# A change to a kernel

A Trainium2 kernel in Tile. Each change is traced through the code before it is run; then its result is given, and at the end why.

## The inputs

From the reference program:

~~~python
D_MODEL = 1024
BATCH = 1
SEQ = 512
DEPTH = 2
N_MIXERS = 2
N_A = (DEPTH + 1) // 2
N_B = DEPTH // 2
N_SUB = 3
D_FF = 2816
FFN_RES = 0.5
EPS = 1e-6
MLA_HEADS = 16
Q_LORA = 384
KV_LORA = 256
QK_NOPE = 64
QK_ROPE = 32
V_HEAD = 64
ROPE_THETA = 10000.0
Q_BLOCK = 128
DIL_GROUPS = ((128, 1), (512, 4), (2048, 16))
N_GROUPS = 3
DIL_HEADS = 16
DIL_HEAD_DIM = 64
DIL_BLOCK = 128
DIL_WIDTH = DIL_HEADS * DIL_HEAD_DIM
N_BUCKETS = 32
MAX_DISTANCE = 2048
kernel_name = "hybrid_mla_dilated_macaron"
_drawn_inputs = setup_inputs
def setup_inputs(seed: int = 0) -> dict:
    key = jax.random.key(seed)
    ks = jax.random.split(key, 20)
    D = D_MODEL
    nrm = lambda k, shape, fan: jax.random.normal(k, shape, jnp.float32) * fan ** -0.5
    return {
        "x": jax.random.normal(ks[0], (BATCH, SEQ, D), jnp.float32),
        "c": jax.random.normal(ks[1], (BATCH, D), jnp.float32),
        "norm_pre": 1.0 + 0.05 * jax.random.normal(ks[2], (DEPTH, N_SUB, D), jnp.float32),
        "norm_post": 1.0 + 0.05 * jax.random.normal(ks[3], (DEPTH, N_SUB, D), jnp.float32),
        "w_mod": nrm(ks[4], (DEPTH, D, N_SUB * 3 * D), D) * 0.5,
        "b_mod": 0.02 * jax.random.normal(ks[5], (DEPTH, N_SUB * 3 * D), jnp.float32),
        "ffn_w_gate": nrm(ks[6], (DEPTH, 2, D, D_FF), D),
        "ffn_w_up": nrm(ks[7], (DEPTH, 2, D, D_FF), D),
        "ffn_w_down": nrm(ks[8], (DEPTH, 2, D_FF, D), D_FF),
        "mla_w_in": nrm(ks[9], (N_A, D, Q_LORA + KV_LORA + QK_ROPE), D),
        "mla_q_norm": 1.0 + 0.05 * jax.random.normal(ks[10], (N_A, Q_LORA), jnp.float32),
        "mla_w_q_up": nrm(ks[11], (N_A, Q_LORA, MLA_HEADS * (QK_NOPE + QK_ROPE)), Q_LORA),
        "mla_kv_norm": 1.0 + 0.05 * jax.random.normal(ks[12], (N_A, KV_LORA), jnp.float32),
        "mla_w_kv_up": nrm(ks[13], (N_A, KV_LORA, MLA_HEADS * (QK_NOPE + V_HEAD)), KV_LORA),
        "mla_w_o": nrm(ks[14], (N_A, MLA_HEADS * V_HEAD, D), MLA_HEADS * V_HEAD),
        "dil_w_in": nrm(ks[15], (N_B, D, N_GROUPS * 3 * DIL_WIDTH), D),
        "dil_w_o": nrm(ks[16], (N_B, DIL_WIDTH, D), DIL_WIDTH),
        "rel_bias": 0.5 * jax.random.normal(ks[17], (N_BUCKETS, N_GROUPS * DIL_HEADS), jnp.float32),
    }
def setup_inputs(seed=0):
    import zlib
    import numpy as np
    out = dict(_drawn_inputs(seed))
    spreads = {}
    factors = {'mla_q_norm': 8.0, 'mla_kv_norm': 3.641}
    for name, (base, spread) in spreads.items():
        noise = np.random.default_rng([zlib.crc32(name.encode()), seed]).standard_normal(out[name].shape)
        drawn = base * np.exp(spread * noise) if base else spread * noise
        out[name] = __import__('jax').numpy.asarray(drawn.astype(out[name].dtype))
    for name, factor in factors.items():
        out[name] = (out[name] * factor).astype(out[name].dtype)
    return out
~~~

## The kernel

This version passes the check below. Parts that the changes do not touch are left out, as marked.

~~~python
from contextlib import ExitStack
import concourse.bass as bass
import concourse.tile as tile
from concourse import mybir
from concourse.masks import make_identity
F32 = mybir.dt.float32
F32R = mybir.dt.float32r
AF = mybir.ActivationFunctionType
ALU = mybir.AluOpType
PSUM = bass.MemoryType.PSUM
PE, ACT, DVE, SP = (getattr(mybir.EngineType, n) for n in ("PE", "Activation", "DVE", "SP"))
P = 128
SEQ = 512
D = 1024
KT = D // P
D_FF = 2816
FT = D_FF // P
GROUPS = ((0, 5), (5, 6), (11, 5), (16, 6))
EPS = 1e-6
PART = 3
# ... lines 21 to 23 left out
SLOTS = 6
KQ = 2
UB = 4
SB = 4
HOT = 400
HEAD = 3
# ... lines 30 to 36 stand in the diff
    return ap.bitcast(F32)
class Halves:
    def __init__(self, parts):
        self.parts = [x.rearrange("p (k c) -> p k c", c=P) for x in parts]
    def __getitem__(self, at):
        rows, k, cols = at
        return self.parts[k // 4][rows, k % 4, cols]
class Sliced:
    def __init__(self, t, src):
        self.t, self.src = t, src
        self.raw = t.ring.tile([P, CH], F32, tag="raw", name="raw", bufs=RAW)
        self.out = [[t.s(F32R), t.s(F32R)] for _ in range(2)]
    def at(self, j):
        return slice(j * SEQ, (j + 1) * SEQ)
    def fetch(self, j):
        self.t.nc.sync.dma_start(self.raw[:, self.at(j)], self.src[:, self.at(j)])
    def top(self, j):
        self.t.nc.scalar.activation(self.out[0][j], self.raw[:, self.at(j)], AF.Copy)
    def low(self, j):
        hi, lo = self.out
        self.t.nc.vector.tensor_tensor(lo[j], self.raw[:, self.at(j)], f(hi[j]), ALU.subtract)
    def parts(self):
        return [Halves(x) for x in self.out]
class Trunk:
    def __init__(self, ctx, tc, a):
        self.ctx, self.tc, self.nc, self.a = ctx, tc, tc.nc, a
        nc = tc.nc
        self.cp = ctx.enter_context(tc.tile_pool(name="const", bufs=1))
        self.ring = ctx.enter_context(tc.tile_pool(name="ring", bufs=SLOTS))
        self.sl = ctx.enter_context(tc.tile_pool(name="sl", bufs=SLICES))
        self.tmp = ctx.enter_context(tc.tile_pool(name="tmp", bufs=2))
        self.ps = ctx.enter_context(tc.tile_pool(name="ps", bufs=4, space=PSUM))
        self.dram = ctx.enter_context(tc.tile_pool(name="dr", bufs=1, space=bass.MemoryType.DRAM))
# ... lines 70 to 76 stand in the diff
        self.gpre = small[:, 144:192].rearrange("p (l n k) -> p l n k", l=2, n=3)
        self.gpost = small[:, 192:240].rearrange("p (l n k) -> p l n k", l=2, n=3)
        self.glat = small[:, 240:245]
        self.ident = self.cp.tile([P, P], F32, name="ident")
        make_identity(nc, self.ident)
        self.ones = self.cp.tile([P, 1], F32, name="ones")
        nc.vector.memset(self.ones, 1.0)
        self.mhalf = self.cp.tile([P, 4], F32, name="mhalf")
        nc.vector.memset(self.mhalf, -0.5)
# ... lines 86 to 91 stand in the diff
        return self.sl.tile([P, SEQ], dtype, tag="s", name="s")
    def t(self, tag, bufs=2):
        return self.tmp.tile([P, SEQ], F32, tag=tag, name=tag, bufs=bufs)
    def load(self, src):
        n = src.shape[-1]
        raw = self.ring.tile([P, CH], F32, tag="raw", name="raw", bufs=RAW)[:, :n]
        self.nc.sync.dma_start(raw, src)
        return raw
    def weights(self, src, flat=False):
        raw = self.load(src)
        n = src.shape[-1]
        hi = self.ring.tile([P, CH], F32R, tag="whi", name="whi")[:, :n]
        lo = self.ring.tile([P, CH], F32R, tag="wlo", name="wlo")[:, :n]
        self.nc.scalar.activation(hi, raw, AF.Copy)
        for r in (slice(0, n // 2), slice(n // 2, n)):
            self.nc.vector.tensor_tensor(lo[:, r], raw[:, r], f(hi[:, r]), ALU.subtract)
        return [t if flat else t.rearrange("p (k c) -> p k c", c=P) for t in (hi, lo)]
# ... lines 109 to 115 left out
    def mm3(self, out, w, m, first, last):
        mm = self.nc.tensor.matmul
        mm(out, w[0], m[0], start=first, stop=False)
        mm(out, w[0], m[1], start=False, stop=False)
        mm(out, w[1], m[0], start=False, stop=last)
        self.count(out.shape[-1] // HT)
    def after(self, n, step):
        self.due.append([n, step])
# ... lines 124 to 131 left out
    def mod_dot(self, raw):
        nc = self.nc
        t = self.tmp.tile([P, 2], F32, tag="mt", name="mt", bufs=4)
        nc.vector.tensor_tensor_reduce(
            raw, raw, self.cs, 1.0, 0.0, ALU.mult, ALU.add, accum_out=t[:, 0:1]
# ... lines 137 to 169 left out
    def mod_out(self, l, n, k, t, total):
        nc = self.nc
        sub, kind = divmod(n, 3)
# ... lines 173 to 191 left out
        for _ in range(n):
# ... lines 193 to 198 left out
        while (sub.l, sub.i) not in self.rows:
# ... lines 200 to 206 left out
    def sums(self, srcs, n, st=None, last=True):
        st, first = st or self.bank("aux"), not st
# ... lines 209 to 219 left out
    def root(self, st, n, width):
        nc = self.nc
        nb = n // P
        with self.tc.high_priority(offset=2 * HOT):
            v = self.tmp.tile([P, 4], F32, tag="ms", name="ms")[:, :nb]
            nc.vector.tensor_scalar(v, st[:, :nb], 1.0 / width, EPS, ALU.mult, ALU.add)
# ... lines 226 to 228 left out
    def spread(self, r, n):
        rb = self.bank("aux")
# ... lines 231 to 243 left out
    def new_h(self):
        self.h = [[self.s(F32R) for k in range(KT)] for p in range(2)]
    def scale(self, sub, k):
        return [m[:, sub.l, sub.i, k : k + 1] for m in (self.A, self.S)]
    def modulate(self, sub, k, lo, hi, src, spare=False):
# ... lines 249 to 252 left out
        if spare:
            nc.scalar.activation(hh, src, AF.Identity, bias=b, scale=a)
            nc.scalar.activation(u, src, AF.Identity, bias=b, scale=a)
            nc.gpsimd.tensor_tensor(hl, u, f(hh), ALU.subtract)
        else:
            nc.vector.tensor_scalar(u, src, a, b, ALU.mult, ALU.add)
            nc.scalar.activation(hh, u, AF.Copy)
            nc.vector.tensor_tensor(hl, u, f(hh), ALU.subtract)
    def square(self, src, junk, total):
        self.nc.scalar.activation(junk, src, AF.Square, scale=D**-0.5, accum_out=total)
    def scale_of(self, ss):
        nc = self.nc
        with self.tc.high_priority(offset=2 * HOT):
            v = self.tmp.tile([P, 2], F32, tag="mv", name="mv", bufs=4)
            nc.vector.scalar_tensor_tensor(v[:, 0:1], ss[:, 0:1], EPS, ss[:, 1:2], ALU.add, ALU.add)
            nc.gpsimd.tensor_tensor(v[:, 1:2], v[:, 0:1], self.mhalf[:, 0:1], ALU.pow)
        return v[:, 1:2]
# ... lines 270 to 276 stand in the diff
            self.square(x[d], out[d], ss[:, d : d + 1])
        r = self.scale_of(ss)
        self.nc.scalar.activation(out[0], x[0], AF.Copy, scale=r)
        self.nc.vector.tensor_scalar(out[1], x[1], r, None, ALU.mult)
    def start(self, sub):
# ... lines 282 to 287 left out
        def fold(k):
            for m in mods:
                self.mod_halves(*m, k, raws.pop((m, k)))
        def feed(us, ks):
# ... lines 292 to 298 stand in the diff
            self.square(x[0], t[0], ss[:, 0:1])
            if last:
                nc.vector.tensor_tensor_reduce(
                    t[1], x[1], x[1], 1.0 / D, 0.0, ALU.mult, ALU.add, accum_out=ss[:, 1:2]
# ... lines 303 to 306 left out
            if last:
                for m, dot in zip(mods, dots):
                    self.mod_sum(*m, 0, dot)
            nc.vector.tensor_scalar(t[0], x[0], r, None, ALU.mult)
            if last:
                nc.scalar.activation(t[1], x[1], AF.Copy, scale=r)
            else:
                nc.vector.tensor_scalar(t[1], x[1], r, None, ALU.mult)
            for k in range(KT):
# ... lines 316 to 318 left out
        def keep(k):
            src, xt[k] = xt[k], self.s()
            nc.scalar.activation(xt[k], src, AF.Copy)
        self.first = sub
        row = self.tmp.tile([P, D], F32, tag="gb", name="gb", bufs=1)[0:1]
# ... lines 324 to 327 left out
        raw.append(self.load(self.a["w_mod"][*mods[1], 0]))
# ... lines 329 to 335 left out
        cb = [self.bank("aux") for d in range(2)]
        one = self.s()[0:1, :P]
        nc.vector.memset(one, 1.0)
        for d in range(2):
            nc.tensor.matmul(cb[d], one, row[:, d * SEQ :][:, :SEQ], start=True, stop=True)
        xt = [self.bank("mm" if k < 4 else "aux") for k in range(KT)]
# ... lines 342 to 366 left out
        for n, kind in sorted([(n, 1) for n in range(1, START)] + [(n, 0) for n in range(1, KT)]):
# ... lines 368 to 380 left out
            self.modulate(sub, n, 0, SEQ, xt[n], n in (3, 5, 7))
            ks.append(n)
            feed(units, (n,))
        for u in units:
            sub.gate_up_out(u, 0, SEQ, banks[u])
    def new_y(self):
        self.y = [[self.s(), self.s()] for _ in range(TT)]
    def y_part(self, i, d, b, first, busy=False):
        nc = self.nc
        with self.tc.high_priority(offset=HOT):
            y = self.y[i][d]
            if not first:
                nc.vector.tensor_tensor(y, b, y, ALU.add)
            elif busy:
                nc.vector.tensor_copy(y, b)
            else:
                nc.scalar.activation(y, b, AF.Copy)
    def y_done(self, i, d):
        with self.tc.high_priority(offset=HOT):
            if d == 0:
                self.ss = self.pair()
            y = self.y[i][d]
            self.square(y, self.t("sq", SB), self.ss[:, d : d + 1])
            self.nc.vector.tensor_tensor(y, y, self.gb[:, d * SEQ : (d + 1) * SEQ], ALU.mult)
    def transition(self, sub, nxt):
        for u in (sub, nxt):
            if u:
                self.settle(u)
        if nxt:
            self.new_h()
        for i in range(TT):
            sub.tail(i)
            self.tile_done(nxt, i)
            if nxt and i % 2:
                self.after(TURN, lambda i=i: self.turn(nxt, i - 1))
            if nxt and i == 1:
                nxt.prepare()
        if nxt:
            for lo in (0, HT):
                for u in range(nxt.heads):
                    nxt.head(u, lo, lo + HT)
        self.count(4 * TURN if not nxt or not nxt.late else 0)
    def tile_done(self, nxt, i):
        nc = self.nc
# ... lines 425 to 436 stand in the diff
            b = self.bank("aux")
            for k in (2 * q, 2 * q + 1):
                for e in range(2):
                    self.nc.tensor.transpose(
                        b[:, k % 2 * HT + e * P :][:, :P],
                        self.y[i + e][k // 4][:, k % 4 * P :][:, :P],
                        self.ident,
                    )
            for k in (2 * q, 2 * q + 1):
# ... lines 446 to 451 stand in the diff
        self.w, self.wd = {}, {}
        self.g = {}
    def group(self, ft):
        return max(q for q, (at, n) in enumerate(GROUPS) if at <= ft)
    def gate_up_load(self, ft, sliced=False):
        t = self.t
        make = t.weights_sliced if sliced else t.weights
# ... lines 459 to 461 left out
    def gate_up_mm(self, ft, lo, hi, banks, ks):
# ... lines 463 to 465 left out
        for k in ks:
            for g in range(2):
                t.mm3(
# ... lines 469 to 472 left out
                    k == KT - 1,
                )
    def gate_up_out(self, ft, lo, hi, banks):
# ... lines 476 to 480 left out
        if j == len(self.g[q][0]):
            for x in self.g[q]:
                x.append(t.s(F32R))
# ... lines 484 to 488 left out
        nc.vector.tensor_tensor(v, s, banks[1], ALU.mult)
        nc.scalar.activation(ghi, v, AF.Copy)
        eng = nc.gpsimd if n < SEQ and ft < HEAD else nc.vector
        eng.tensor_tensor(glo, v, f(ghi), ALU.subtract)
    def head(self, ft, lo, hi):
        banks = [self.t.bank()[:, : hi - lo] for g in range(2)]
        self.gate_up_mm(ft, lo, hi, banks, range(KT))
# ... lines 496 to 506 left out
    def down(self, q, i):
        t = self.t
        at, m = GROUPS[q]
# ... lines 510 to 526 left out
    def rest(self):
        t = self.t
        last = len(GROUPS) - 1
        for q, (at, n) in enumerate(GROUPS):
# ... lines 531 to 537 left out
class Pipe:
# ... lines 539 to 543 left out
    def step(self):
# ... lines 545 to 552 left out
class Mixer:
# ... lines 554 to 557 left out
    def out_weights(self, j):
        t = self.t
        if j not in self.wo:
            self.wo[j] = t.weights(t.a[self.w_o][j], flat=True)
    def products(self, b, i, d, js):
        t = self.t
        for j in js:
            self.out_weights(j)
            t.mm3(
                b,
                [x[j][:, i * P : (i + 1) * P] for x in self.o],
                [x[:, d * SEQ : (d + 1) * SEQ] for x in self.wo[j]],
                j in (0, PART),
                j in (PART - 1, KT - 1),
            )
    def part(self, n):
        i, d = divmod(n, 2)
        b = self.t.bank()
        self.products(b, i, d, range(PART))
        self.t.y_part(i, d, b, True, self.busy)
    def tail(self, i):
        t = self.t
        b = [None, None]
        for d in range(2):
            b[d] = t.bank()
            self.products(b[d], i, d, range(PART, KT - (i == 0)))
# ... lines 584 to 586 left out
        if i == 0:
            for d in range(2):
                self.products(b[d], i, d, (KT - 1,))
                t.y_part(i, d, b[d], False)
                t.y_done(i, d)
    def put_o(self, src):
        t, nc = self.t, self.t.nc
        hi, lo = t.s(F32R), t.s(F32R)
        nc.scalar.activation(hi, src, AF.Copy)
        nc.vector.tensor_tensor(lo, src, f(hi), ALU.subtract)
        self.o[0].append(hi)
# ... lines 598 to 603 stand in the diff
    def head(self, u, lo, hi):
        t, nc = self.t, self.t.nc
        n = hi - lo
        if lo == 0:
            if u == 0:
                self.lat, self.sq = {}, {}
                self.latn = {}
                self.cos, self.sin, self.mask = [t.s() for _ in range(3)]
                for q, x in enumerate((self.cos, self.sin, self.mask)):
                    nc.sync.dma_start(x, t.a["mla_tab"][q])
            if u not in self.w:
                self.w[u] = t.weights(t.a["mla_in"][u])
            self.lat[u] = t.s()
        b = t.bank()[:, :n]
        for k in range(KT):
            t.mm3(
                b, [x[:, k, :] for x in self.w[u]], [x[k][:, lo:hi] for x in t.h], k == 0, k == KT - 1
            )
        lat = self.lat[u][:, lo:hi]
        if u == 2:
            t1, t2 = t.t("u", UB)[:, :n], t.t("u", UB)[:, :n]
            r, s = slice(64, 96), slice(96, 128)
            nc.vector.tensor_tensor(t1[r], b[r], self.cos[r, lo:hi], ALU.mult)
            nc.vector.tensor_tensor(t2[r], b[s], self.sin[s, lo:hi], ALU.mult)
            nc.vector.tensor_tensor(lat[r], t1[r], t2[r], ALU.add)
            return
        nc.scalar.activation(lat, b, AF.Copy)
        self.sq[u, lo] = t.sq(lat, n)
        for us, at in (((0, 1), 0), ((3, 4, 5), 2)):
            if u == us[-1]:
                self.norm(us, at, lo, hi)
    def prepare(self):
        self.w = {u: self.t.weights_sliced(self.t.a["mla_in"][u]) for u in range(2)}
    def norm(self, us, at, lo, hi):
# ... lines 638 to 642 left out
        def apply(r):
            rb = t.spread(r, n)
            for j, u in enumerate(us):
                if lo == 0:
                    self.latn[u] = [t.s(F32R) for _ in range(2)]
# ... lines 648 to 661 left out
    def value(self, j, e):
        t = self.t
        if not self.wv:
            self.wv += [t.weights(t.a["mla_v"][k], flat=True) for k in range(2)]
        b = t.bank()
        for k in range(2):
            ls = [x[:, j * P : (j + 1) * P] for x in self.latn[k]]
            t.mm3(b, ls, [x[:, e * SEQ : (e + 1) * SEQ] for x in self.wv[k]], k == 0, k == 1)
        self.v[j, e] = t.s()
        t.nc.scalar.activation(self.v[j, e], b, AF.Copy)
# ... lines 672 to 676 left out
    def key(self, g, p):
# ... lines 678 to 732 left out
    def attend(self, c, i, pipe):
# ... lines 734 to 757 left out
        def turn(i):
            n = (i + 1) * P
            tag = "gg" if i % 2 else "silu"
            ps = [t.bank("aux")]
            ys = [t.t(tag)]
            if i < 2:
                ps.append(ps[0][:, n:])
                ys.append(ys[0][:, n:])
            else:
                ps.append(t.bank("aux"))
                ys.append(t.t(tag))
            for e in range(2):
                for j in range(i + 1):
                    r = slice(j * P, (j + 1) * P)
                    nc.tensor.transpose(ps[e][:, r], box[i][e][:, r], t.ident)
            if i < 2:
                nc.vector.tensor_copy(ys[0][:, : 2 * n], ps[0][:, : 2 * n])
            else:
                nc.scalar.activation(ys[0][:, :n], ps[0][:, :n], AF.Copy)
                nc.vector.tensor_copy(ys[1][:, :n], ps[1][:, :n])
            box[i] = ys
        def weigh(i):
            if i == 0:
                box["o"] = t.bank("aux")
            elif i % 2:
                for q in (i - 1, i):
                    products(q)
            if i == 3:
                self.put_o(box["o"])
# ... lines 787 to 798 left out
        pipe.push(i, score, turn, weigh)
    def rest(self):
# ... lines 801 to 803 left out
        self.key(0, 0)
        self.value(0, 0)
        self.value(1, 0)
        self.key(0, 1)
# ... lines 808 to 810 left out
        self.value(2, 0)
# ... lines 812 to 818 left out
        for ns in ((3, 4, 5), (6, 7)):
            pipe.step()
            for n in ns:
                self.part(n)
# ... lines 823 to 828 stand in the diff
    BLOCKS = (
        (0, ((0, 384, 128, 0), (1, 256, 256, 0))),
        (0, ((2, 128, 256, 0), (3, 0, 256, 0))),
        (1, tuple((j, j * P, P, 256) for j in range(4))),
        (2, tuple((j, j * P, P, 384) for j in range(4))),
    )
    def tables(self):
        t, nc = self.t, self.t.nc
        self.tv = t.dram.tile([3, 16, 384], F32, name="tv")
        hot = [t.s() for _ in range(3)]
# ... lines 839 to 841 left out
        for g in range(3):
            nc.sync.dma_start(hot[g][0:33, 0:384], t.a["dil_hot"][g])
            b = t.bank("aux")
# ... lines 845 to 850 left out
    def bias_of(self, h):
# ... lines 852 to 854 left out
        def put(dst, g, cols):
            v = self.tv[g, h]
            rows = dst.shape[0]
            src = bass.AP(tensor=v.tensor, offset=v.offset, ap=[[1, rows], [1, cols]])
            nc.sync.dma_start(dst, src)
# ... lines 860 to 865 left out
    def order(ap, g):
        if g == 0:
            return ap
        if g == 1:
            return ap.rearrange("p (l r) -> p r l", r=4)
        return ap.rearrange("p (l a j) -> p j a l", a=4, j=4)
    @staticmethod
    def back(ap):
        step, n = ap.ap[-1]
        return bass.AP(
            tensor=ap.tensor, offset=ap.offset + step * (n - 1), ap=[*ap.ap[:-1], [-step, n]]
        )
    @staticmethod
    def split(ap, g):
        if g == 0:
            return ap
# ... lines 882 to 888 stand in the diff
            self.pairs = {}
            self.later = None
        self.tile(0, self.ORDER[u], lo, hi)
    def prepare(self):
        t = self.t
        self.wt = {(0, u): t.weights_sliced(t.a["dil_in"][0, u]) for u in self.ORDER[:2]}
    def tile(self, p, u, lo, hi):
        t, nc = self.t, self.t.nc
        g, kind = divmod(u, 3)
        n = hi - lo
        if lo == 0:
            if (p, u) not in self.wt:
                self.wt[p, u] = t.weights(t.a["dil_in"][p, u])
            self.qkv[p, u] = t.s()
        w = self.wt[p, u]
        b = t.bank()[:, :n]
        for k in range(KT):
            t.mm3(b, [x[:, k, :] for x in w], [x[k][:, lo:hi] for x in t.h], k == 0, k == KT - 1)
        dst = self.qkv[p, u]
        runs = (SEQ, P, 32)[g]
        part = runs * n // SEQ
        at = runs * lo // SEQ
        if kind:
            at = runs - at - part
        for q in range(1 if g < 2 else 4):
            if g == 0:
                out, src = dst[:, at : at + part], b
            elif g == 1:
                out = dst.rearrange("p (r l) -> p r l", r=4)[:, :, at : at + part]
                src = self.order(b, 1)
            else:
                out = self.split(dst, 2)[:, q, :, at : at + part]
                src = self.order(b, 2)[:, q]
            if kind:
                src = self.back(src)
            nc.scalar.activation(out, src, AF.Copy)
        turn, self.later = self.later, None
        if turn:
            turn()
        if kind == 2:
            def turn():
                x = t.bank("aux")
                for j in range(4):
                    r = slice(j * P, (j + 1) * P)
                    nc.tensor.transpose(x[:, r], dst[:, r], t.ident)
                v = self.qkv[p, u] = t.s()
                nc.vector.tensor_copy(v, x)
            self.later = turn
    def scores(self, p, u, tag="mm"):
        t, nc = self.t, self.t.nc
        if u == 0:
            self.pairs.pop(p - 2, None)
            self.pairs[p] = {
                "bias": self.bias.pop(p),
                "m": t.tmp.tile([P, 3, 4, 2], F32, tag="dm", name="dm", bufs=2),
                "z": t.tmp.tile([P, 3, 4, 2], F32, tag="dz", name="dz", bufs=2),
                "y": {},
            }
        pair = self.pairs[p]
        g, blocks = self.BLOCKS[u]
        q, k = self.qkv[p, 3 * g], self.qkv[p, 3 * g + 1]
        s = [t.bank(tag) for _ in range(2)]
        y = [t.t("sq", SB) if u < 2 else t.t("u", UB) for _ in range(2)]
        at = 0
        for i, k0, n, b0 in blocks:
            for e in range(2):
                rows = slice(64 * e, 64 * e + 64)
                nc.tensor.matmul(
                    s[e][:, at : at + n],
                    q[rows, i * P : (i + 1) * P],
                    k[rows, k0 : k0 + n],
                    start=True,
                    stop=True,
                )
            at += n
        for e in range(2):
            pair["y"][u, e] = y[e]
            at = 0
            for i, k0, n, b0 in blocks:
                c = slice(at, at + n)
                nc.vector.tensor_tensor_reduce(
                    y[e][:, c],
                    s[e][:, c],
                    pair["bias"][e][:, b0 : b0 + n],
                    -0.125,
                    3e38,
                    ALU.add,
                    ALU.min,
                    accum_out=pair["m"][:, g, i, e : e + 1],
                )
                at += n
        if u == 3:
            self.tops_out(pair)
    def biases(self, p):
        self.bias[p] = [self.bias_of(2 * p + e) for e in range(2)]
    def natural(self, dram, src):
        nc = self.t.nc
        nc.sync.dma_start(dram[0].rearrange("(j p) v -> p j v", p=P), src[:, 0])
        for a in range(4):
            nc.sync.dma_start(
                dram[1].rearrange("(l a j) v -> a l j v", a=4, j=4)[a], src[32 * a : 32 * a + 32, 2]
            )
    def tops_out(self, pair):
        t = self.t
        m0 = t.dram.tile([2, SEQ, 2], F32, tag="m0", name="m0", bufs=2)
        self.natural(m0, pair["m"])
        x = pair["x"] = t.tmp.tile([P, 2, 4, 2], F32, tag="x4", name="x4", bufs=2)
        t.nc.sync.dma_start(x, m0.rearrange("g (p r) v -> p g r v", r=4))
    def tops(self, pair):
        t, nc = self.t, self.t.nc
        m, x = pair["m"], pair["x"]
        t0 = t.dram.tile([SEQ, 2], F32, tag="t0", name="t0", bufs=2)
        top = t.tmp.tile([P, 3, 4, 2], F32, tag="y4", name="y4", bufs=2)
# ... lines 1002 to 1009 left out
        pair["top"] = top
    def exps(self, p, us):
        nc = self.t.nc
        pair = self.pairs[p]
        for u in us:
            g, blocks = self.BLOCKS[u]
            for e in range(2):
                y = pair["y"][u, e]
                at = 0
                for i, k0, n, b0 in blocks:
                    c = y[:, at : at + n]
                    one = slice(e, e + 1)
                    nc.scalar.activation(
                        c,
                        c,
                        AF.Exp,
                        bias=pair["top"][:, g, i, one],
                        scale=-1.0,
                        accum_out=pair["z"][:, g, i, one],
                    )
                    at += n
    def norm(self, pair):
        t, nc = self.t, self.t.nc
        z = pair["z"]
        z0 = t.dram.tile([2, SEQ, 2], F32, tag="z0", name="z0", bufs=2)
        self.natural(z0, z)
        x = pair["x"] = t.tmp.tile([P, 2, 4, 2], F32, tag="x4", name="x4", bufs=2)
        nc.sync.dma_start(x, z0.rearrange("g (p r) v -> p g r v", r=4))
    def norm_out(self, pair):
        t, nc = self.t, self.t.nc
        x, z = pair["x"], pair["z"]
        d0 = t.dram.tile([2, SEQ], F32, tag="d0", name="d0", bufs=2)
        d = t.tmp.tile([P, 2, 4], F32, tag="w4", name="w4", bufs=2)
        dr = d.rearrange("p e r -> p r e")
        nc.vector.tensor_tensor(dr, x[:, 0], x[:, 1], ALU.add)
        nc.vector.tensor_tensor(dr, dr, z[:, 1], ALU.add)
        nc.vector.reciprocal(d, d)
        nc.sync.dma_start(d0.rearrange("e (p r) -> p e r", r=4), d)
        r = pair["r"] = t.s()
        for e in range(2):
            nc.sync.dma_start(r[64 * e : 64 * e + 64], d0[e : e + 1].broadcast_to([64, SEQ]))
    TURNS = (
# ... lines 1052 to 1056 left out
    def turn(self, p, step):
        self.turn_down(p, step, self.turn_up(p, step))
    def turn_up(self, p, step):
        t, nc = self.t, self.t.nc
        pieces = self.TURNS[step][2]
        y = self.pairs[p]["y"]
        b = [t.bank("aux") for e in range(2)] if pieces else []
        for e, x in enumerate(b):
            for c, (u, j) in enumerate(pieces):
                nc.tensor.transpose(
                    x[:, c * P : (c + 1) * P], y[u, e][:, j * P : (j + 1) * P], t.ident
                )
        return b
# ... lines 1070 to 1076 stand in the diff
                nc.vector.tensor_copy(x[:, :n], b[e][:, :n])
            else:
                nc.vector.transpose(x, self.pairs[p]["y"][3, e])
    def weigh(self, p, step, first=0, last=3):
        t, nc = self.t, self.t.nc
        g, _, _, products = self.TURNS[step]
# ... lines 1083 to 1089 stand in the diff
                out, rhs = pair["acc"][rows], pair[step][e][:, c0 : c0 + n]
                if g == 0:
                    out = out[:, at : at + n]
                elif g == 1:
                    out = self.order(out, 1)[:, at]
                else:
                    out = self.order(out, 2)[:, at]
# ... lines 1097 to 1150 stand in the diff
        t = self.t
        t.gates(self)
        self.of = []
# ... lines 1154 to 1191 stand in the diff
            for n in range(6):
                self.part(n)
            for n, step in enumerate(order):
                self.turn(7, step)
                if n:
                    self.weigh(7, order[n - 1], order[0], order[-1])
                if n in (0, 1):
# ... lines 1199 to 1204 stand in the diff
        t = Trunk(ctx, tc, a)
        subs = [{"ffn": Ffn, "mla": Mla, "dil": Dil}[kind](t, l, i) for kind, l, i in plan]
        first = subs[0]
        t.todo = [
            (s.l, 3 * s.i + n, k)
            for s in subs
            for n in ((2,) if s is first else range(3))
            for k in range(KT)
        ]
        with tc.manual_schedule(engines={SP}):
            t.start(first)
        for s, nxt in zip(subs, subs[1:] + [None]):
            s.rest()
            t.transition(s, nxt)
# ... lines 1219 to 1224 left out
def layout(i):
    import numpy as np
    c = np.ascontiguousarray
    g = {k: np.asarray(v) for k, v in i.items()}
    out = {}
    out["x"] = c(g["x"][0].reshape(TT, P, D))
    def cols(v):
        return v.reshape(-1, P).T
# ... lines 1233 to 1239 left out
    out["w_mod"] = c(g["w_mod"].transpose(0, 2, 1).reshape(2, 9, KT, P, D))
    gu = np.stack([g["ffn_w_gate"], g["ffn_w_up"]], axis=2)
    out["w_gu"] = c(gu.reshape(2, 2, 2, KT, P, FT, P).transpose(0, 1, 5, 2, 4, 3, 6)).reshape(
        2, 2, FT, 2, P, CH
    )
    out["w_down"] = c(g["ffn_w_down"].reshape(2, 2, FT, P, D))
# ... lines 1246 to 1249 left out
    def tiles(w):
        k, n = w.shape[0] // P, w.shape[1] // P
        return c(w.reshape(k, P, n, P).transpose(2, 1, 0, 3)).reshape(n, P, k * P)
    out["mla_in"] = tiles(w)
    kv = g["mla_w_kv_up"][0].reshape(256, 16, 128)
    q = g["mla_w_q_up"][0].reshape(384, 16, 96)
    kn = tiles(kv[:, :, :64].reshape(256, 1024)).reshape(4, 2, P, 256)
    qn = tiles(q[:, :, :64].reshape(384, 1024)).reshape(4, 2, P, 384)
    qr = tiles(q[:, :, 64:].reshape(384, 512))
    out["mla_qk0"] = c(np.concatenate([kn[:, 0], kn[:, 1], qr], axis=2))
    out["mla_qk1"] = c(np.concatenate([qn[:, 0], qn[:, 1]], axis=2))
    out["mla_v"] = c(kv[:, :, 64:].reshape(2, P, 1024))
    out["mla_o"] = c(g["mla_w_o"][0].reshape(KT, P, D))
    ang = np.arange(SEQ, dtype=np.float32)[None, :] * (
# ... lines 1264 to 1266 left out
    cos = np.tile(np.cos(ang), (8, 1))
    sin = np.tile(np.concatenate([-np.sin(ang), np.sin(ang)]), (4, 1))
    mask = np.zeros((P, SEQ))
    mask[:, SEQ - P :] = np.where(np.arange(P)[None, :] <= np.arange(P)[:, None], 0.0, -1e30)
# ... lines 1271 to 1276 stand in the diff
    hot[:, 32, :] = -1e30
    for q, (dil, top, most) in enumerate(((1, 127, 128), (4, 127, 127), (16, 31, 31))):
        for rel in range(most + 1):
            hot[q, bucket(rel * dil), top + rel] = 8.0
# ... lines 1281 to 1284 left out
def kernel(**inputs):
    import numpy as np
    import concourse.bacc as bacc
    from concourse.bass_utils import run_bass_kernel_spmd
    arrays = layout(inputs)
    nc = bacc.Bacc("TRN2", target_bir_lowering=False, num_devices=1)
    a = {
        n: nc.dram_tensor(n, v.shape, mybir.dt.from_np(v.dtype), kind="ExternalInput").ap()
        for n, v in arrays.items()
    }
    a["out"] = nc.dram_tensor("out", (TT, P, D), F32, kind="ExternalOutput").ap()
# ... lines 1296 to 1299 left out
    return np.ascontiguousarray(o.reshape(1, SEQ, D))
~~~

## The check

Each version is built for the chip and then run in the instruction-level simulator with its race detector on. The run must end, and the outputs must be finite and agree with the reference within bounds. A version can fail by a data race, a semaphore race, a deadlock, NaN or inf, wrong values, a read of memory that it has not written, or a refusal by the build. The simulator fills memory that was never written with NaN and refuses most reads of bytes that still belong to an earlier tile. Tile gives a tile its slot at its first write; tiles of one tag take their slots in the order in which the code first writes them, while other ready work may be reordered; a deadlock over slots is found when the kernel is built.

## Change 1, to the kernel above

~~~diff
--- before.py
+++ after.py
@@ -30,7 +30,6 @@
 SPARE = (2, 3)
 TURN = 26
 START = 4
-LEAD = 5
 HT = SEQ // 2
 TT = SEQ // P
 def f(ap):
@@ -70,7 +69,9 @@
         self.due = []
         self.todo = []
         self.rows = {}
-        self.x = self.cp.tile([P, TT, D], F32, name="x")
+        self.parked = {}
+        self.xp = ctx.enter_context(tc.tile_pool(name="xp", bufs=TT))
+        self.x = [self.wide() for i in range(TT)]
         self.cs = self.cp.tile([P, D], F32, name="cs")
         self.small = small = self.cp.tile([P, 144 + 48 + 48 + 5], F32, name="small")
         self.bmod = small[:, 0:144].rearrange("p (l n k) -> p l n k", l=2, n=9)
@@ -86,6 +87,8 @@
         self.A = self.cp.tile([P, 2, 3, KT], F32, name="mA")
         self.S = self.cp.tile([P, 2, 3, KT], F32, name="mS")
         self.G = self.cp.tile([P, 2, 3, KT], F32, name="mG")
+    def wide(self):
+        return self.xp.tile([P, D], F32, tag="x", name="x")
     def bank(self, tag="mm"):
         return self.ps.tile([P, SEQ], F32, tag=tag, name=tag)
     def s(self, dtype=F32):
@@ -270,7 +273,7 @@
     def pair(self):
         return self.tmp.tile([P, 2], F32, tag="ss", name="ss", bufs=6)
     def halves(self, i):
-        return [self.x[:, i, d * SEQ : (d + 1) * SEQ] for d in range(2)]
+        return [self.x[i][:, d * SEQ : (d + 1) * SEQ] for d in range(2)]
     def normal(self, i, out):
         ss, x = self.pair(), self.halves(i)
         for d in range(2):
@@ -292,7 +295,7 @@
             for u in us:
                 sub.gate_up_mm(u, 0, SEQ, banks[u], ks)
         def stream(i):
-            nc.sync.dma_start(self.x[:, i], self.a["x"][i])
+            nc.sync.dma_start(self.x[i], self.a["x"][i])
         def rise(i):
             t, ss, x = [self.s(), self.s()], self.pair(), self.halves(i)
             last = i == TT - 1
@@ -425,12 +428,20 @@
         r = self.scale_of(self.ss)
         for d in range(2):
             c = slice(d * SEQ, (d + 1) * SEQ)
-            x = self.x[:, i, c]
+            x = self.x[i][:, c]
             nc.vector.scalar_tensor_tensor(x, self.y[i][d], r, x, ALU.mult, ALU.add)
             if not nxt:
                 nc.sync.dma_start(self.a["out"][i][:, c], x)
         if nxt:
             self.normal(i, self.y[i])
+            if nxt.parks:
+                self.park(i)
+    def park(self, i):
+        to = self.parked[i] = self.dram.tile([P, D], F32, name=f"park{i}")
+        self.nc.sync.dma_start(to, self.x[i])
+    def unpark(self, i):
+        self.x[i] = self.wide()
+        self.nc.sync.dma_start(self.x[i], self.parked[i])
     def turn(self, nxt, i):
         lo = i * P
         for q in range(KT // 2):
@@ -446,6 +457,7 @@
                 self.modulate(nxt, k, lo, lo + HT, b[:, k % 2 * HT :][:, :HT], k in SPARE)
 class Ffn:
     heads = HEAD
+    parks = False
     late = False
     def __init__(self, t, l, i):
         self.t, self.l, self.i, self.s = t, l, i, 0 if i == 0 else 1
@@ -598,6 +610,7 @@
         self.o[1].append(lo)
 class Mla(Mixer):
     heads = 6
+    parks = False
     late = True
     busy = False
     w_o = "mla_o"
@@ -823,6 +836,7 @@
         pipe.flush()
 class Dil(Mixer):
     heads = 6
+    parks = True
     late = False
     busy = True
     w_o = "dil_o"
@@ -882,7 +896,9 @@
         if g == 1:
             return ap.rearrange("p (r l) -> p r l", r=4)
         return ap.rearrange("p (j a l) -> p j a l", j=4, a=4)
-    ORDER = (0, 1, 3, 4, 6, 7, 2, 5, 8)
+    ORDER = (0, 1, 3, 4, 6, 7)
+    BLOCKS_V = {0: (0, 4), 4: (4, 7)}
+    LAST = (5, 2, 8)
     def head(self, u, lo, hi):
         if lo == 0 and u == 0:
             self.qkv = {}
@@ -1070,7 +1086,7 @@
     def turn_down(self, p, step, b):
         t, nc = self.t, self.t.nc
         _, tag, pieces, _ = self.TURNS[step]
-        out = self.pairs[p][step] = [t.t(tag) for e in range(2)]
+        out = self.pairs[p][step] = [t.t(tag) if step < 2 else t.s() for e in range(2)]
         for e, x in enumerate(out):
             if pieces:
                 n = len(pieces) * P
@@ -1083,7 +1099,6 @@
         pair = self.pairs[p]
         if step == first:
             pair["acc"] = t.bank("aux")
-        v = self.qkv[p, 3 * g + 2]
         for nth, (kt, c0, n, at) in enumerate(products):
             for e in range(2):
                 rows = slice(64 * e, 64 * e + 64)
@@ -1097,54 +1112,106 @@
                     rhs = rhs.rearrange("p (a l) -> p a l", a=4)
                 nc.tensor.matmul(
                     out,
-                    v[:, kt * P + 64 * e :][:, :64],
+                    self.value(p, g, kt, e),
                     rhs,
                     start=step == first and nth == 0,
                     stop=step == last and nth == 3,
                     skip_group_check=True,
                 )
-        if step == last:
-            x = t.s()
-            nc.vector.tensor_tensor(x, pair["acc"], pair["r"], ALU.mult)
-            self.of.append(x)
-    def values(self, p, steps):
-        for n in steps:
-            self.weigh(p, n)
+    def value(self, p, g, kt, e):
+        if p == 7:
+            return self.qkv[p, 3 * g + 2][:, kt * P + 64 * e :][:, :64]
+        first = max(q for q in self.BLOCKS_V if q <= p)
+        return self.v[g][kt][:, (p - first) * P + 64 * e :][:, :64]
+    def finish(self, p):
+        t, nc = self.t, self.t.nc
+        x = t.s()
+        nc.vector.tensor_tensor(x, self.pairs[p]["acc"], self.pairs[p]["r"], ALU.mult)
+        self.of.append(x)
+    def loads(self):
+        qk = [[("dil_in", (p, u), (p, u)) for u in self.ORDER] for p in range(8)]
+        for p in range(7):
+            yield from qk[p + 1]
+            if p in self.BLOCKS_V:
+                for g in range(3):
+                    for j in range(4):
+                        yield f"dil_v{p}", (g, j), (p, g, j)
+        for u in self.LAST:
+            yield "dil_in", (7, u), (7, u)
+        for j in range(PART):
+            yield None, j, None
     def ahead(self, n):
-        while self.coming and self.ahead_of < n:
-            p, u = self.coming.pop(0)
-            self.ahead_of += 1
-            if p == "out":
-                self.out_weights(u)
+        t = self.t
+        for name, at, key in [x for x in (next(self.coming, None) for _ in range(n)) if x]:
+            if name is None:
+                self.out_weights(at)
+            elif name == "dil_in":
+                self.wt[key] = t.weights(t.a[name][at])
             else:
-                self.wt[p, u] = self.t.weights(self.t.a["dil_in"][p, u])
+                self.wt[key] = t.weights(t.a[name][at], flat=True)
+    def keys_of(self, h, g, j):
+        step, _ = h.ap[-1]
+        at, ap = (
+            (511 - P * j, [[-step, P]]),
+            (508 + j, [[-4 * step, P]]),
+            (496 + j, [[4 * step, 4], [-16 * step, 32]]),
+        )[g]
+        return bass.AP(tensor=h.tensor, offset=h.offset + step * at, ap=[h.ap[0], *ap])
+    def value_tile(self, p, g, j):
+        t, nc = self.t, self.t.nc
+        n = (self.BLOCKS_V[p][1] - p) * P
+        if (g, j) == (0, 0):
+            self.made = []
+        if j == 0:
+            wide = [t.wide() for _ in range(2)] if g < 2 else []
+            halves = [x[:, d * SEQ : (d + 1) * SEQ] for x in wide for d in range(2)]
+            self.made.append(halves or [t.s() for _ in range(4)])
+        b = t.bank()[:, :n]
+        for k in range(KT):
+            w = [x[:, k % 2 * n :][:, :n] for x in self.wt[p, g, k // 2]]
+            h = [self.keys_of(x[k], g, j) for x in t.h]
+            t.mm3(b, h, w, k == 0, k == KT - 1)
+            if j == 3 and k % 2:
+                self.ahead(1)
+        nc.scalar.activation(self.made[g][j][:, :n], b, AF.Copy)
+        if (g, j) == (2, 3):
+            self.v = self.made
     def slot(self, p, n):
         if n == 0:
             if p:
-                b = self.turn_up(p - 1, 2)
-                self.values(p - 1, (0, 1))
+                up = [self.turn_up(p - 1, step) for step in range(2)]
+                for step in range(2):
+                    self.turn_down(p - 1, step, up[step])
             self.scores(p, 0)
             self.scores(p, 1)
             if p:
-                self.turn_down(p - 1, 2, b)
                 self.turn(p - 1, 3)
         elif n == 1:
+            if p == 7:
+                self.scores(p, 2)
+                self.scores(p, 3, "aux")
             if p:
-                self.values(p - 1, (2, 3))
-            self.scores(p, 2)
-            self.scores(p, 3, "aux")
-        elif n == 6:
+                for step in range(4):
+                    self.weigh(p - 1, step)
+            if p < 7:
+                self.scores(p, 2)
+                self.scores(p, 3, "aux")
+        elif n == 4:
             self.biases(p + 1)
-        elif n > 6:
-            self.turn(p, n - 7)
+        elif n == 5:
+            self.turn(p, 2)
     def beside(self, p, n):
-        if n == 3:
+        if n == 1 and p:
+            self.norm_out(self.pairs[p - 1])
+        elif n == 2 and p:
+            self.finish(p - 1)
+        elif n == 3:
             self.tops(self.pairs[p])
+            self.exps(p, (2,))
         elif n == 4:
-            self.exps(p, (2,))
-        elif n == 5:
             self.exps(p, (0, 1))
-        elif n == 6:
+    def behind(self, p, n):
+        if n == 5:
             self.exps(p, (3,))
             self.norm(self.pairs[p])
     def rest(self):
@@ -1154,38 +1221,36 @@
         self.bias = {}
         self.tables()
         self.biases(0)
-        tiles = [(0, u) for u in self.ORDER[6:]] + [(p, u) for p in range(1, 8) for u in self.ORDER]
-        self.coming = tiles + [("out", j) for j in range(PART)]
-        self.ahead_of = 0
+        self.coming = self.loads()
         with t.tc.manual_schedule(engines={PE, ACT, DVE}):
-            for at, (p, u) in enumerate(tiles):
-                n = self.ORDER.index(u)
-                if p:
-                    self.slot(p - 1, n)
-                if (p, n) == (7, 8):
-                    self.scores(7, 0)
-                self.ahead(at + LEAD)
-                if p:
-                    self.beside(p - 1, n)
-                self.tile(p, u, 0, SEQ)
-                if p and n == 8:
-                    self.norm_out(self.pairs[p - 1])
+            self.ahead(4)
+            for p in range(7):
+                values = [(p, g, j) for g in range(3) for j in range(4) if p in self.BLOCKS_V]
+                for n, at in enumerate([(p + 1, u) for u in self.ORDER] + values):
+                    self.slot(p, n)
+                    if n < 8:
+                        self.ahead(1)
+                    self.beside(p, n)
+                    if n < 6:
+                        self.tile(*at, 0, SEQ)
+                    else:
+                        self.value_tile(*at)
+                    self.behind(p, n)
+            for n, u in enumerate(self.LAST):
+                self.slot(7, n)
+                self.ahead(1)
+                self.beside(7, n)
+                self.tile(7, u, 0, SEQ)
         self.later()
-        b = self.turn_up(6, 2)
-        self.values(6, (0, 1))
-        self.turn_down(6, 2, b)
-        self.turn(6, 3)
-        self.scores(7, 1)
         for x in self.of[:PART]:
             self.put_o(x)
         t.new_y()
-        self.scores(7, 2)
-        self.values(6, (2, 3))
-        self.scores(7, 3)
         self.tops(self.pairs[7])
         for x in self.of[PART:]:
             self.put_o(x)
-        self.exps(7, range(4))
+        for i in range(TT):
+            t.unpark(i)
+        self.exps(7, (2, 0, 1, 3))
         self.norm(self.pairs[7])
         order = (2, 0, 1, 3)
         with t.tc.manual_schedule(engines={PE, DVE}):
@@ -1199,6 +1264,7 @@
                     self.part(6 + n)
             self.norm_out(self.pairs[7])
             self.weigh(7, order[-1], order[0], order[-1])
+            self.finish(7)
         self.put_o(self.of[-1])
 def build(tc, a, plan):
     with ExitStack() as ctx:
@@ -1271,6 +1337,9 @@
     out["mla_tab"] = np.stack([cos, sin, mask]).astype(np.float32)
     w = g["dil_w_in"][0].reshape(1024, 3, 3, 8, 128).transpose(0, 3, 1, 2, 4).reshape(1024, 9216)
     out["dil_in"] = tiles(w).reshape(8, 9, P, CH)
+    w = g["dil_w_in"][0].reshape(4, 2, P, 3, 3, D)[:, :, :, :, 2].transpose(3, 0, 2, 1, 4)
+    for p, (at, end) in Dil.BLOCKS_V.items():
+        out[f"dil_v{p}"] = c(w[..., at * P : end * P]).reshape(3, 4, P, 2 * (end - at) * P)
     out["dil_o"] = c(g["dil_w_o"][0].reshape(KT, P, D))
     out["rel_bias"] = c(g["rel_bias"])
     hot = np.zeros((3, 33, 384), np.float32)
~~~

### Trace

1. The diff, hunk by hunk.
 - `LEAD` goes.
 - `self.x` changes from one const tile to four `[P, D]` tiles, tag "x", in pool `xp` with `bufs=TT` (4). `wide()` makes them; `halves`, `stream` and `tile_done` index `self.x[i]`.
 - `park` and `unpark` copy x to DRAM tiles `park0..3` and back. The `parks` flag is True only for `Dil`.
 - `Dil.ORDER` shrinks to the six q/k tiles. `BLOCKS_V` and `LAST` are new.
 - `turn_down` takes `t.s()` for steps 2 and 3.
 - `weigh` reads `self.value(...)`, and `finish` does the division.
 - `loads`, `keys_of` and `value_tile` are new, and the body of `ahead` is rewritten. Values are computed as [keys, features] for pairs 0-3 and 4-6, in "mm" banks, from "whi"/"wlo" ring tiles `dil_v0` and `dil_v4`.
 - `slot`, `beside` and `rest` are reordered, and `behind` is new. `layout` adds `dil_v0` and `dil_v4`.

2. x storage. The four wide tiles take 4 × 4 KiB per partition, the same 16 KiB as the old const tile. `tile_done` updates x, runs `normal`, then `park` reads x, so the parked copy holds the updated residual. Are four wide tiles enough for the values? `value_tile` takes two for g=0 and two for g=1, which is four. Those of p=4 need the p=0 values to be finished. The last reader is `weigh(3, …)` in `slot(4, 1)`, ahead of n=6. `unpark` follows `weigh(6, …)` in `slot(7, 1)`. This closes.

3. Key order. The old `tile` stored reversed runs: g0 column i came from 511-i; g1 (r, l) from 508+r-4l; g2 (j, a, l) from 496+j+4a-16l. `keys_of` gives 511-128j-i, 508+j-4l and 496+j+4a-16l. The least g2 index is 496+0-16·31 = 0 and the greatest 496+3+12 = 511, so it stays in bounds and all three match.

4. Value weights. `reshape(4, 2, P, 3, 3, D)` with kind 2, then `transpose(3, 0, 2, 1, 4)`, gives (g, k//2, P, k%2, column). `value_tile` reads `self.wt[p, g, k // 2]` at `k % 2 * n`, with n=512 for p=0 and 384 for p=4. Output is [128, n] fp32, at most 2 KiB, one bank. `value` offsets by `(p - first) * P + 64 * e`, which agrees.

5. PE operands. The stationary operand is SBUF with partitions from dim 0 and signed later steps, so partition addressing is kept. The Trainium skill does not say how the builder treats a two-dimensional stationary free pattern for g2; nothing printed rejects it.

6. Does every weight exist before it is read, and does the ring have room? `SLOTS = 6` gives "whi" and "wlo" six slots each, since `weights` passes no `bufs` for them. `loads` yields: qk1 #1-6, v0 #7-18, qk2 #19-24, qk3 #25-30, qk4 #31-36, qk5 #37-42, v4 #43-54, then the rest.

7. First trip, p=0. `self.ahead(4)` issues 4. For n=0..5 one is issued before each tile and one consumed, so #10 is out before tile 5. n=6 and n=7 issue #11 and #12: the live set is g0's four and g1's two, exactly 6. At g0, j=3, each odd k retires one weight and issues one (#13-16). g1 issues #17-20 and g2 #21-24. The first block runs without waiting on a future tile.

8. The count after p=0: issued 4 + 8 + 12 = 24, consumed 6 + 12 = 18. The lead has grown from 4 to 6.

9. Middle trips, p=1..3. At n=0 `self.ahead(1)` issues a seventh live tile, #25. Its first write, `nc.scalar.activation(hi, raw, AF.Copy)`, waits for #19, released by the matmuls of `tile(2, 0)` later in the code. Is that already a cycle? ACT waits on PE. PE needs only an "mm" bank, freed by the DVE reductions of `scores`, which stand before #25's subtract on DVE. So PE proceeds and ACT resumes. It is slow, not circular. Each trip issues 6 and consumes 6; p=4 starts with 42 issued, 36 consumed.

10. p=4, n=0..5 issues #43-48 and consumes qk5. The six slots then hold g0 weights 0-3 (#43-46) and g1 weights 0-1 (#47-48). n=6 issues #49, which needs #43's slot; n=7 issues #50, which needs #44's. All g0 weights are read again in each of j=0..3, so #43 is free only after g0, j=3, k=1.

11. ACT order follows the code, since `rest` is under `manual_schedule(engines={PE, ACT, DVE})`: hi#49, copy g0j0, hi#50, copy g0j1, copy g0j2, hi#51, hi#52, hi#53, hi#54, copy g0j3. The last five arise because `self.ahead(1)` sits inside the k loop, before `nc.scalar.activation(self.made[g][j][:, :n], b, AF.Copy)`. The skill page on PSUM likewise states that the ScalarE queue is strict FIFO.

12. Does PE get through g0? "mm" has `bufs=4`, and earlier banks were drained by earlier copies. g0j0..j3 take all four banks without any help from ACT. After j=3, k=1 and k=3, #43 and #44 free, so hi#49, copy j0, hi#50, copies j1 and j2 run. After k=5 and k=7, #45 and #46 free, so hi#51 and hi#52 run.

13. Next, hi#53 needs the slot of #47, g1 weight 0, whose last reader is g1, j=3, k=1 on PE. PE starts g1: j=0, 1, 2 take the three banks released by copies g0j0-2. g1 j=3 needs a fourth bank. The only candidate still holds g0j3, whose copy stands behind hi#53 on ACT; the copies of g1j0-2 stand later still. Thus ACT hi#53 waits for PE g1j3, PE g1j3 waits for ACT copy g0j3, and that waits behind hi#53.

14. Could DVE break it? DVE writes only `lo` here and frees no "mm" bank in this stretch. Could slot choice break it? Ring tiles are first written in code order, all six are live (g1 0-3, g2 0-1), and four banks are held. No alternative slot exists. g1's four weights are loaded, so data is not the obstacle.

15. Remaining places. `slot(7, 1)` scores before weighing, and pair 7 keeps transposed values through `self.later`. `SLICES` is in left-out lines, so the "s" pool cannot be totalled. These come after the stall or cannot be decided.

16. Forecast: the cycle in the second value block follows from printed counts and fixed engine order, on every schedule. Slot allocation should find it at build time as a deadlock, before any value is compared.

Verdict before the run: it deadlocks (chance of passing: 4 in 100).

### Result

The version was refused by the build.

~~~text
AssertionError: matmul: the stationary operand (lhsT) lowers to [[512, 128], [-1, 128]], whose free dimension has a negative step; the compiler back end reads the stationary operand back to front, so lhsT cannot be reversed (the compiler back end: "RHS AP cannot have negative stride")
  line 1283, in build: s.rest()
  line 1237, in rest: self.value_tile(*at)
  line 1173, in value_tile: t.mm3(b, h, w, k == 0, k == KT - 1)
  line 121, in mm3: mm(out, w[0], m[0], start=first, stop=False)
~~~

## Trying a fix

The build refuses the stationary operand [[512, 128], [-1, 128]]: 128 partitions, then 128 columns read backwards. `keys_of` makes it at g=0 with `[[-step, P]]`, and `value_tile` passes it to `mm3` as `w[0]`; g=1 (-4) and g=2 (-16) repeat the slip. A repair needs positive steps while each value row still meets its score. Starts 384-128j, j and j with steps 1, 4 and (4, 16) keep each block's keys but reverse a run. DVE can write y reversed for pairs 0-6; `turn_up` then undoes the block swap in 256-column runs, and 32-column transposes undo g=2's swap of a. Pair 7 keeps both old orders. Separately, steps 10 to 13 find a lead of six weights; `n < 6` holds it at four.

~~~diff
--- before.py
+++ after.py
@@ -984,5 +984,5 @@
                 c = slice(at, at + n)
                 nc.vector.tensor_tensor_reduce(
-                    y[e][:, c],
+                    self.back(y[e][:, c]) if p < 7 else y[e][:, c],
                     s[e][:, c],
                     pair["bias"][e][:, b0 : b0 + n],
@@ -1080,4 +1080,6 @@
         for e, x in enumerate(b):
             for c, (u, j) in enumerate(pieces):
+                if p < 7 and u < 2:
+                    j = ((0, 2, 1), (1, 0, 3, 2))[u][j]
                 nc.tensor.transpose(
                     x[:, c * P : (c + 1) * P], y[u, e][:, j * P : (j + 1) * P], t.ident
@@ -1092,4 +1094,10 @@
                 n = len(pieces) * P
                 nc.vector.tensor_copy(x[:, :n], b[e][:, :n])
+            elif p < 7:
+                for c in range(16):
+                    at = 32 * (c ^ 3)
+                    nc.vector.transpose(
+                        x[:, 32 * c : 32 * c + 32], self.pairs[p]["y"][3, e][:, at : at + 32]
+                    )
             else:
                 nc.vector.transpose(x, self.pairs[p]["y"][3, e])
@@ -1153,7 +1161,7 @@
         step, _ = h.ap[-1]
         at, ap = (
-            (511 - P * j, [[-step, P]]),
-            (508 + j, [[-4 * step, P]]),
-            (496 + j, [[4 * step, 4], [-16 * step, 32]]),
+            (SEQ - P - P * j, [[step, P]]),
+            (j, [[4 * step, P]]),
+            (j, [[4 * step, 4], [16 * step, 32]]),
         )[g]
         return bass.AP(tensor=h.tensor, offset=h.offset + step * at, ap=[h.ap[0], *ap])
@@ -1229,5 +1237,5 @@
                 for n, at in enumerate([(p + 1, u) for u in self.ORDER] + values):
                     self.slot(p, n)
-                    if n < 8:
+                    if n < 6:
                         self.ahead(1)
                     self.beside(p, n)
~~~

All stationary steps become positive, and minima and exponential sums ignore column order. With a lead of four, a value group starts with four live weights and requests the next four only as its own retire, so six slots suffice. Risks: the two-dimensional stationary pattern of g=2 may be refused, the left-out `TURNS` pieces are inferred, and the hidden `SLICES` may be too small for the "s" tiles. These keep the forecast near even. Chance of passing: 50 in 100.

The patched version was refused by the build.

~~~text
AssertionError: matmul: the stationary operand (lhsT) lowers to [[512, 128], [4, 4], [16, 32]], which must be a [K, M] pattern with exactly one free dimension (got 3 dims including the partition dim); slice or rearrange lhsT so its free dims merge (the compiler back end: "RHS AP can only have one free dimension")
  line 1291, in build: s.rest()
  line 1245, in rest: self.value_tile(*at)
  line 1181, in value_tile: t.mm3(b, h, w, k == 0, k == KT - 1)
  line 121, in mm3: mm(out, w[0], m[0], start=first, stop=False)
~~~

### A second try, on top of the first

The first fault is gone: the negative steps no longer appear, and g=0 and g=1 got past the matmul. The patch fell short at g=2, whose stationary operand lowers to [[512, 128], [4, 4], [16, 32]]: 128 partitions, then two free dimensions where one is required. They cannot merge because a=4 runs outermost. Block j nevertheless holds exactly the tokens j+4m, with m=4l+a, so start j, step 4 and count 128 reads them in one dimension, as g=1 does. The score columns must then be in m order. After `back`, a column is 32(3-a)+l, and `vector.transpose` on 32 by 32 blocks cannot mix the four a. Four copies into x, four PE transposes into an "aux" bank and a copy back supply that order and leave query columns as before.

~~~diff
--- before.py
+++ after.py
@@ -1095,9 +1095,13 @@
                 nc.vector.tensor_copy(x[:, :n], b[e][:, :n])
             elif p < 7:
-                for c in range(16):
-                    at = 32 * (c ^ 3)
-                    nc.vector.transpose(
-                        x[:, 32 * c : 32 * c + 32], self.pairs[p]["y"][3, e][:, at : at + 32]
-                    )
+                src = self.pairs[p]["y"][3, e].rearrange("p (j a l) -> p a j l", j=4, a=4)
+                dst = x.rearrange("p (j l a) -> p a j l", j=4, a=4)
+                for a in range(4):
+                    nc.vector.tensor_copy(dst[:, a], src[:, 3 - a])
+                z = t.bank("aux")
+                for j in range(4):
+                    r = slice(j * P, (j + 1) * P)
+                    nc.tensor.transpose(z[:, r], x[:, r], t.ident)
+                nc.vector.tensor_copy(x, z)
             else:
                 nc.vector.transpose(x, self.pairs[p]["y"][3, e])
@@ -1163,5 +1167,5 @@
             (SEQ - P - P * j, [[step, P]]),
             (j, [[4 * step, P]]),
-            (j, [[4 * step, 4], [16 * step, 32]]),
+            (j, [[4 * step, P]]),
         )[g]
         return bass.AP(tensor=h.tensor, offset=h.offset + step * at, ap=[h.ap[0], *ap])
~~~

All three groups now have one positive free step, and x, with four transposes per head, holds keys j+4m on its partitions. Step 3 takes one "aux" bank per head after the banks of steps 0 and 1 were copied out, so no new cycle is expected. The hidden `SLICES`, the inferred `TURNS` pieces and the reversed DVE output remain as risks, as does any fault after this point of the build. Chance of passing: 57 in 100.

The patched version passed the check.

The run confirms the check only, since the patched version was not run on a chip. The patch cures both refusals and keeps the [keys, features] values. It gives up two early weight loads at n=6 and 7. For pairs 0-6 it replaces the blockwise transposes of `turn_down` step 3 with copies and PE transposes through one "aux" bank per head. The lead of six weights that the first try names is found in steps 8 and 9 of the trace; steps 10 to 13 find the cycle that follows from it. The left-out `TURNS` entries were guessed at. No run tested `if n < 6:` alone, so the ring cycle remains unproven.

## Why change 1 failed

Two build rules decide the case, and both come from the messages: the stationary operand of a plain matmul (no `perf_mode`), as it lowers, may have no negative step in its free dimension, and it must have exactly one free dimension once the free dims that can merge have merged. The second stood behind the first, because g=2 is built after g=0 and g=1.

The Trainium skill's TensorE page gives a column step from -1,023 to 1,024 elements as a condition for fast weight load on non-fp32 weights. That does not show that a reversed stationary operand builds.

In the printed lines the kernel before the change met both rules. It applied `back` and the g=2 regrouping to the input of a ScalarE copy, and the matmuls and transposes then took the stored result in plain slices with one positive free step.

On a chip. The build refuses this version, so no program exists and nothing reaches a chip.

The trace in hindsight. Step 5 went wrong on the sign. It took signed later steps as preserved and therefore legal. Its question about a two-dimensional free pattern for g2 was the right one, and the first try's run answered it with a refusal; closing with "nothing printed rejects it" was no ground for passing it. Step 3 had already derived 511-128j-i without asking which operand receives it. The printed clue was `src = self.back(src)` ahead of `nc.scalar.activation(out, src, AF.Copy)`: the kernel reversed on ScalarE, whereas `keys_of` moved the reversal into `lhsT`.

Step 16 ranked the ring cycle first, yet the operand check fires while `mm` is being called, in the first value block.

The cycle of steps 10 to 13 recounts correctly and is likely real, but no run showed it. The patched version's `if n < 6:` removes it by the count, since the lead no longer grows from 4 to 6 in the first value block.

To carry over. When a change moves a reversal or a regrouping out of a copy and into a matmul operand, check the sign of every free step of the stationary operand, and the number of its free dimensions, against the builder's rules before counting slots.
